# A change to a kernel

A Trainium2 kernel in Tile. Each change is traced through the code before it is run; then its result is given, and at the end why.

## The inputs

From the reference program:

~~~python
D_MODEL = 1024
BATCH = 1
SEQ = 1024
DEPTH = 2
N_A_LAYERS = DEPTH // 2
N_B_LAYERS = DEPTH - N_A_LAYERS
CONV_WIDTH = 31
FOX_HEADS = 16
FOX_HEAD_DIM = D_MODEL // FOX_HEADS
MEM_LEN = 256
MEM_HEADS = 4
MEM_HEAD_DIM = D_MODEL // MEM_HEADS
D_FF = 4 * D_MODEL
Q_BLOCK = 128
RMS_EPS = 1e-6
LN_EPS = 1e-5
kernel_name = "yoco_conformer_fox_hybrid"
_drawn_inputs = setup_inputs
def setup_inputs(seed: int = 0) -> dict:
    key = jax.random.key(seed)
    ks = iter(jax.random.split(key, 40))
    def nrm(shape, scale):
        return jax.random.normal(next(ks), shape, jnp.float32) * scale
    def gain(shape):
        return 1.0 + nrm(shape, 0.05)
    D = D_MODEL
    return {
        "x": nrm((BATCH, SEQ, D), 1.0),
        "mem": nrm((BATCH, MEM_LEN, D), 1.0),
        "norm_mix_g": gain((DEPTH, D)),
        "norm_mem_g": gain((DEPTH, D)),
        "norm_memsrc_g": gain((DEPTH, D)),
        "norm_ff_g": gain((DEPTH, D)),
        "mem_wq": nrm((DEPTH, D, D), D ** -0.5),
        "mem_wk": nrm((DEPTH, D, D), D ** -0.5),
        "mem_wv": nrm((DEPTH, D, D), D ** -0.5),
        "mem_wo": nrm((DEPTH, D, D), 0.5 * D ** -0.5),
        "ff_w1": nrm((DEPTH, D, D_FF), D ** -0.5),
        "ff_w2": nrm((DEPTH, D_FF, D), 0.5 * D_FF ** -0.5),
        "conv_pw1_w": nrm((N_A_LAYERS, D, 2 * D), D ** -0.5),
        "conv_pw1_b": nrm((N_A_LAYERS, 2 * D), 0.02),
        "conv_dw_w": nrm((N_A_LAYERS, CONV_WIDTH, D), CONV_WIDTH ** -0.5),
        "conv_dw_b": nrm((N_A_LAYERS, D), 0.02),
        "conv_ln_g": gain((N_A_LAYERS, D)),
        "conv_ln_b": nrm((N_A_LAYERS, D), 0.02),
        "conv_pw2_w": nrm((N_A_LAYERS, D, D), 0.5 * D ** -0.5),
        "conv_pw2_b": nrm((N_A_LAYERS, D), 0.02),
        "kv_norm_g": gain((D,)),
        "kvf_w": nrm((D, 2 * D + FOX_HEADS), D ** -0.5),
        "fgate_b": 3.0 + nrm((FOX_HEADS,), 0.5),
        "fox_wq": nrm((N_B_LAYERS, D, D), D ** -0.5),
        "fox_wo": nrm((N_B_LAYERS, D, D), 0.5 * D ** -0.5),
        "final_norm_g": gain((D,)),
    }
def setup_inputs(seed=0):
    import zlib
    import numpy as np
    out = dict(_drawn_inputs(seed))
    spreads = {}
    factors = {'norm_mix_g': 3.057,
     'norm_mem_g': 8.0,
     'norm_memsrc_g': 8.0,
     'conv_pw1_b': 7.631,
     'conv_dw_b': 4.435,
     'conv_ln_g': 3.036,
     'conv_ln_b': 8.0,
     'kv_norm_g': 6.351}
    for name, (base, spread) in spreads.items():
        noise = np.random.default_rng([zlib.crc32(name.encode()), seed]).standard_normal(out[name].shape)
        drawn = base * np.exp(spread * noise) if base else spread * noise
        out[name] = __import__('jax').numpy.asarray(drawn.astype(out[name].dtype))
    for name, factor in factors.items():
        out[name] = (out[name] * factor).astype(out[name].dtype)
    return out
~~~

## The kernel

This version passes the check below. Parts that the changes do not touch are left out, as marked.

~~~python
import math
from contextlib import ExitStack, contextmanager
from functools import partial
from collections import defaultdict
from itertools import chain
import concourse.bass as bass
import concourse.tile as tile
from concourse import mybir
from concourse._compat import with_exitstack
from concourse.masks import make_causal_mask, make_identity
F32 = mybir.dt.float32
F32R = mybir.dt.float32r
AF = mybir.ActivationFunctionType
ALU = mybir.AluOpType
AX = mybir.AxisListType
PSUM = bass.MemoryType.PSUM
P = 128
D = 1024
S = 1024
NCH = D // P
HALF = 512
MEM = 256
MEM_HEADS = 4
FF = 4096
FFC = 1024
HEADS = 16
HD = 64
TAPS = 31
PAD = TAPS - 1
SMALL_FIRST = 4000
# ... lines 31 to 42 stand in the diff
COLS = {}
_n = 0
for _name, _w in (
    ("mix0", 8), ("mix1", 8), ("mem0", 8), ("mem1", 8), ("src0", 8), ("src1", 8),
    ("ff0", 8), ("ff1", 8), ("kv", 8), ("final", 8),
    ("pw1_b", 16), ("dw_b", 8), ("ln_g", 8), ("ln_b", 8), ("pw2_b", 8), ("dw_w", 8 * TAPS),
):
    COLS[_name] = _n
    _n += _w
NCOLS = _n
class Halves:
    def __init__(self, pool):
        self.tiles = [
            [pool.tile([P, HALF], F32, name=f"x{c}{t}") for t in range(2)] for c in range(NCH)
        ]
    def __getitem__(self, index):
        _, c, sl = index
        t = sl.start // HALF
        return self.tiles[c][t][:, sl.start - t * HALF : sl.stop - t * HALF]
@with_exitstack
def trunk(ctx, tc, a, out):
    nc = tc.nc
    act, dve, pool, pe = nc.scalar, nc.vector, nc.gpsimd, nc.tensor
    const = ctx.enter_context(tc.tile_pool(name="const", bufs=1))
    wp = ctx.enter_context(tc.tile_pool(name="w", bufs=2))
    dram = ctx.enter_context(tc.tile_pool(name="dram", bufs=1, space=bass.MemoryType.DRAM))
# ... lines 69 to 81 left out
    def in_order():
        traced = nc.cur_bb.bb.instructions
        last = traced[-1]
        yield
        start = next(k for k in reversed(range(len(traced))) if traced[k] is last) + 1
        before = {}
        for i in traced[start:]:
            if i.engine in before:
                tc.add_manual_dep(
                    i, before[i.engine],
                    mybir.DependencyInfo(mybir.DependencyClass.NoSync, mybir.DependencyReason.DATA),
                    reason="in order",
                )
            before[i.engine] = i.name
    xpool = ExitStack()
# ... lines 97 to 99 left out
    def load_x(x, src, sl):
        for c in range(NCH):
            nc.sync.dma_start(x[:, c, sl], src[:, c, sl])
    X = open_x()
    hpool = None
    nrm = ctx.enter_context(tc.tile_pool(name="nrm", bufs=2))
    shift(nrm)
    ps = ctx.enter_context(tc.tile_pool(name="ps", bufs=2, space=PSUM))
    def bank(p):
        return p.tile([P, HALF], F32, name="mm", tag="mm")
    def banks(n):
        return tc.tile_pool(name="pm", bufs=n, space=PSUM)
    def split(hi, lo, src, sub=None):
        act.copy(hi, src)
        (sub or dve).tensor_tensor(lo, src, hi.bitcast(F32), op=ALU.subtract)
    def token_mean(acc):
        m = bank(ps)[:, : acc.shape[-1] // P]
# ... lines 117 to 119 left out
    def spread(v):
        nb = v.shape[-1]
        r = bank(ps)
        with tc.high_priority(offset=SMALL_FIRST):
# ... lines 124 to 129 left out
    def sum_of_squares(chunks):
        n = chunks[0].shape[-1]
        acc = nrm.tile([P, HALF], F32, name="acc", tag="t", bufs=4)[:, :n]
        for c, ch in enumerate(chunks):
            if c == 0:
                act.activation(acc, ch, AF.Square)
            else:
                sq = nrm.tile([P, HALF], F32, name="t", tag="t", bufs=4)[:, :n]
                act.activation(sq, ch, AF.Square)
                dve.tensor_tensor(acc, acc, sq, op=ALU.add)
        return acc
    def inverse_rms(chunks, eps):
        acc = sum_of_squares(chunks)
        with tc.high_priority(offset=SMALL_FIRST):
            return rms_of_sums(acc, eps)
    def rms_of_sums(acc, eps):
        m = token_mean(acc)
        nb = m.shape[-1]
        v = nrm.tile([P, 4], F32, name="v")[:, :nb]
        dve.tensor_scalar(v, m, eps, None, op0=ALU.add)
        r = nrm.tile([P, 4], F32, name="r")[:, :nb]
        pool.tensor_tensor(r, v, mhalf[:, :nb], op=ALU.pow)
        return r
    def by_coming(sl):
        return [X[:, c, sl] for c in ((0, 1, 4, 5, 2, 3, 6, 7) if sl.start == 0 else (0, 1, 4, 5, 6, 7, 2, 3))]
    def rmsnorm_split(tiles, chunks, gain=None, coming=None):
        rb = spread(inverse_rms(coming or chunks, RMS_EPS))
        n = chunks[0].shape[-1]
        for c, ch in enumerate(chunks):
            t = nrm.tile([P, HALF], F32, name="h", tag="t", bufs=4)[:, :n]
            if gain:
                dve.scalar_tensor_tensor(t, ch, col(gain, c), rb, op0=ALU.mult, op1=ALU.mult)
            else:
                dve.tensor_tensor(t, ch, rb, op=ALU.mult)
            split(*tiles[c], t)
    @contextmanager
    def operand_pool():
        nonlocal hpool
        with tc.tile_pool(name="h", bufs=1, reuse_waits="tile") as hpool:
# ... lines 169 to 171 left out
    def normalize(hs, gain, sl):
        rmsnorm_split(
            [[y[:, sl] for y in h] for h in hs], [X[:, c, sl] for c in range(NCH)], gain, by_coming(sl)
        )
    def normalized(gain=None):
        hs = operands()
        for sl in HALVES:
            normalize(hs, gain, sl)
        return hs
    def weights(src, gain=None):
        n = src.shape[-1]
        raw = wp.tile([P, NCH, P], F32, name="raw", tag="raw", bufs=2)[:, :, :n]
        nc.sync.dma_start(raw, src)
# ... lines 185 to 187 left out
        wh = wp.tile([P, NCH, P], F32R, name="wh", tag="wh")[:, :, :n]
        wl = wp.tile([P, NCH, P], F32R, name="wl", tag="wl")[:, :, :n]
        split(wh, wl, raw)
        return wh, wl
    def passes(a, b):
        return ((a[0], b[0]),) if len(a) == 1 else ((a[1], b[0]), (a[0], b[1]), (a[0], b[0]))
    def product(out_ps, terms):
        terms = [p for t in terms for p in passes(*t)]
        for i, (x, y) in enumerate(terms):
            pe.matmul(out_ps, x, y, start=i == 0, stop=i == len(terms) - 1)
# ... lines 198 to 201 left out
    def linear(pm, get, n, hs, evac, sls=HALVES):
        for m in range(n):
            w = get(m)
            for sl in sls:
                t = bank(pm)
                product(t, by_weights(w, hs, sl))
                evac(m, sl, t)
    def linear_by_halves(pm, get, n, hs, evac):
        for sl in HALVES:
            linear(pm, get, n, hs, evac, (sl,))
    def add_to_x(m, sl, t):
        dve.tensor_tensor(X[:, m, sl], t, X[:, m, sl], op=ALU.add)
    def conv_layer(pm, prep):
        with tc.tile_pool(name="conv", bufs=2) as cp:
            for sl in HALVES:
                next(prep)
                load_x(X, a["xT"], sl)
# ... lines 219 to 223 left out
            def layer_norm(s, acc):
                nm = nrm.tile([P, 4], F32, name="nm")
# ... lines 226 to 228 left out
                C = [X[:, m, HALVES[s]] for m in range(NCH)]
                for c in C:
                    dve.tensor_tensor(c, c, nmb, op=ALU.add)
                rb = spread(inverse_rms(C, LN_EPS))
                for m, c in enumerate(C):
                    dve.tensor_tensor(c, c, rb, op=ALU.mult)
                    act.activation(c, c, AF.Silu, bias=col("ln_b", m), scale=col("ln_g", m))
                    split(*(y.rearrange("p (n s) -> p s n", s=2)[:, s, :] for y in ss[m]), c)
            def add_x(m, sl, t):
                x = nrm.tile([P, HALF], F32, name="x", tag="t", bufs=4)
                nc.sync.dma_start(x, a["xT"][:, m, sl])
                dve.scalar_tensor_tensor(
                    X[:, m, sl], t, col("pw2_b", m), x, op0=ALU.add, op1=ALU.add
# ... lines 242 to 273 left out
    def gated_unit(pm, cp, m, ws, hs, u, sl):
        sg = cp.tile([P, HALF], F32, name="sg")
        for j, w in zip((1, 0), ws):
# ... lines 277 to 280 left out
            else:
                dve.scalar_tensor_tensor(
                    u[:, :, sl.start // 2 : sl.stop // 2],
                    t.rearrange("p (n s) -> p s n", s=2), col("pw1_b", m),
                    sg.rearrange("p (n s) -> p s n", s=2), op0=ALU.add, op1=ALU.mult,
                )
    def tap_sums(cp):
        n = TAPS // 2
        w = par[:, COLS["dw_w"] : COLS["dw_w"] + NCH * TAPS].rearrange("p (m t) -> p m t", m=NCH)
        sums = cp.tile([P, NCH, n + 1], F32, name="sums", bufs=1)
        dve.tensor_copy(sums[:, :, n : n + 1], w[:, :, 2 * n :])
        two = w[:, :, : 2 * n].rearrange("p m (t s) -> p m t s", s=2)
        dve.tensor_tensor(sums[:, :, :n], two[:, :, :, 0], two[:, :, :, 1], op=ALU.add)
        return sums
    def convolve(cp, m, u, sums):
# ... lines 296 to 299 left out
        dve.tensor_tensor(d0, even[:, : n + k], odd[:, : n + k], op=ALU.subtract)
        dve.tensor_tensor(d1, even[:, 1 : n + k], odd[:, : n + k - 1], op=ALU.subtract)
        both = cp.tile([P, n], F32, name="both")
        dve.tensor_scalar(
            both, odd[:, :n], sums[:, 0:1], col("dw_b", m), op0=ALU.mult, op1=ALU.add
        )
        for j in range(1, k + 1):
            dve.scalar_tensor_tensor(
                both, odd[:, j : j + n], sums[:, j : j + 1], both, op0=ALU.mult, op1=ALU.add
            )
        out = [X[:, m, sl] for sl in HALVES]
        for s, d, taps in ((0, d0, k + 1), (1, d1, k)):
            y = both
            for j in range(taps):
                w = col("dw_w", m * TAPS + 2 * j + s)
                dve.scalar_tensor_tensor(
                    out[s], d[:, j : j + n], w, y, op0=ALU.mult, op1=ALU.add
                )
                y = out[s]
    mats = [
        (
            dram.tile([P, NCH, D], F32, name=f"mqk{layer}"),
            dram.tile([NCH, P, NCH, P], F32, name=f"mvo{layer}"),
        )
        for layer in range(2)
# ... lines 325 to 327 left out
    def prep_pools(n):
        with tc.tile_pool(name="prep", bufs=2) as pp, tc.tile_pool(name="pps", bufs=n, space=PSUM) as pq:
            yield pp, pq
    def memory_matrices(pp, pq, layer):
        wq, wk, wv, wo = (a[f"mem_{n}{layer}"] for n in ("wq", "wk", "wv", "wo"))
        ad, vd = mats[layer]
        def get(src):
            raw = pp.tile([P, NCH, P], F32, name="praw", bufs=3)
            nc.sync.dma_start(raw, src)
            return raw
        mem = pp.tile([P, NCH, MEM], F32, name="mem", bufs=1)
        nc.sync.dma_start(mem, a["memT"])
        if layer == 0:
            r = inverse_rms([mem[:, c, :] for c in range(NCH)], RMS_EPS)
# ... lines 342 to 344 left out
        for c in range(NCH):
            act.activation(mem[:, c, :], mem[:, c, :], AF.Copy, scale=col(f"src{layer}", c))
        for h in range(MEM_HEADS):
            kv = []
            for w, n in ((wk, "kt"), (wv, "vt")):
                t = bank(pq).rearrange("p (c m) -> p c m", c=2)
                for c in range(2):
                    x = get(w[2 * h + c])
                    product(t[:, c, :], [((x[:, k, :],), (mem[:, k, :],)) for k in range(NCH)])
                o = pp.tile([P, 2, MEM], F32, name=n, bufs=1)
                if w is wk:
                    if layer == h == 0:
                        dve.tensor_copy(rt, r)
                        dve.tensor_copy(rs, spread(r))
                    rb = mem_r[1].unsqueeze(1).to_broadcast([P, 2, MEM])
                    with tc.high_priority(offset=SMALL_FIRST):
                        dve.tensor_tensor(o, t, rb, op=ALU.mult)
                else:
                    act.copy(o, t)
# ... lines 364 to 366 left out
            for j in range(2):
                x = get(wq[h, j])
                for g in range(2):
                    t = bank(pq).rearrange("p (f m) -> p f m", f=2)
                    o = pp.tile([P, 4, P], F32, name="o").rearrange("p (f b) n -> p f (b n)", f=2)
                    for f in range(2):
# ... lines 373 to 375 left out
                        gain = col(f"mem{layer}", 4 * j + 2 * g + f)
# ... lines 377 to 381 left out
            for j in range(2):
                x = get(wo[h, j])
                for mc in range(2):
                    t = bank(pq)
# ... lines 386 to 401 left out
    def mem_attention(layer):
        ad, vd = mats[layer]
        with (
            operand_pool(),
            banks(4) as pm,
            tc.tile_pool(name="mps", bufs=2, space=PSUM) as pq,
            tc.tile_pool(name="mp", bufs=1) as pp,
            tc.tile_pool(name="mt", bufs=2) as tp,
        ):
            A = operands()
            for c in range(NCH):
                raw = wp.tile([P, NCH, P], F32, name="raw", tag="raw", bufs=2)
                nc.sync.dma_start(raw.rearrange("p k n -> p (k n)"), ad[:, c, :])
                split(*A[c], raw.rearrange("p k n -> p (k n)"))
            def scores(xs, sc, blk):
                scale = sc[:, blk : blk + 1]
                for g in range(2):
                    s = bank(pm)
                    product(s, [
                        (
                            [x[:, blk * P : (blk + 1) * P] for x in xs[k]],
                            [y[:, g * HALF : (g + 1) * HALF] for y in A[k]],
# ... lines 424 to 426 left out
                    p = tp.tile([P, HALF], F32, name="p", bufs=3)
                    mx = tp.tile([P, 2], F32, name="mx")
                    dve.reduce_max(mx, s.rearrange("p (h m) -> p h m", h=2), axis=AX.X)
# ... lines 430 to 442 left out
            def transposed(pt, blk, g, p):
                t = bank(pq)
                for i in range(4):
                    pe.transpose(t[:, i * P : (i + 1) * P], p[:, i * P : (i + 1) * P], ident)
                split(
# ... lines 448 to 450 left out
            late = None
            for sl in HALVES:
                sc = tp.tile([P, 16], F32, name="sc")[:, :4]
                r = inverse_rms([X[:, c, sl] for c in range(NCH)], RMS_EPS)
                dve.tensor_scalar(sc, r, 1.0 / math.sqrt(D // MEM_HEADS), None, op0=ALU.mult)
                pt = [pp.tile([P, NCH, HALF], F32R, name=f"pt{x}") for x in "hl"]
                probs = [[x[:, k, :] for x in pt] for k in range(NCH)]
                xs = [[pp.tile([P, HALF], F32R, name=f"xs{x}{c}") for x in "hl"] for c in range(NCH)]
                for c in range(NCH):
                    split(*xs[c], X[:, c, sl])
                for blk in range(4):
                    for g, p in scores(xs, sc, blk):
                        if late:
                            transposed(*late)
                        late = pt, blk, g, p
                early = [(weights(vd[m]), bank(pm)) for m in range(2)]
                half = HALF // 2
                for w, t in early:
                    product(t[:, :half], by_weights(w, probs, slice(0, half)))
                transposed(*late)
                late = None
                for m in range(NCH):
                    w, t = early[m] if m < len(early) else (weights(vd[m]), bank(pq))
                    rest = slice(half if m < len(early) else 0, HALF)
                    product(t[:, rest], by_weights(w, probs, rest))
                    add_to_x(m, sl, t)
    def mlp(layer, copy=None):
# ... lines 478 to 489 stand in the diff
            tc.tile_pool(name="ops", bufs=14, reuse_waits="tile") as op,
            tc.tile_pool(name="mw", bufs=2, reuse_waits="tile") as pw,
            banks(6) as pm,
        ):
# ... lines 494 to 499 stand in the diff
                else:
                    src = w2[(g - UP) // 4, g % 4 + 4 * j]
                r = pw.tile([P, NCH, P], F32, name=f"r{j}")
                nc.sync.dma_start(r, src)
                for i in range(2):
                    raws[g, f"b{i + 1}{j + 1}"] = r[:, 4 * i : 4 * i + 4, :]
            def combine(g, name):
                x, y = {"t1": ("b12", "b11"), "t2": ("b22", "t1"), "t3": ("b22", "b12"), "t4": ("b21", "t2")}[name]
# ... lines 508 to 518 stand in the diff
                    (g, b, x, (g, c), pm)
                    for b, x, c in (("b11", "a11", "c11"), ("b21", "a12", "c11"), ("b12", "a11", "c12"), ("b22", "a12", "c12"))
                ]
            for g in (1, 0):
                for b, x, c in (("b11", "a21", "c21"), ("b12", "a21", "c22"), ("b21", "a22", "c21"), ("b22", "a22", "c22")):
                    if g:
                        again[len(steps)] = {"b11": 4, "b21": 5, "b12": 6, "b22": 7}[b]
                    steps.append((g, b, x, (g, c), pm if g else ps))
# ... lines 527 to 534 stand in the diff
                before[n].append(partial(f, *args))
            def at_end(n, f, *args):
                after[n].append(partial(f, *args))
# ... lines 538 to 549 stand in the diff
                for out, x1, op_, x2 in (
                    (z, y, ALU.add, z), (y, a11, ALU.subtract, y), (a11, z, ALU.subtract, a11), (a12, a12, ALU.subtract, a11),
# ... lines 552 to 563 stand in the diff
                second["rb"] = spread(second["r"])
            def open_operand(x):
                acts[x] = operand()[0]
# ... lines 567 to 598 stand in the diff
                xpool = ExitStack()
                up_tiles.append(up_pool.enter_context(
                    tc.tile_pool(name="mu", bufs=16, side="right", reuse_waits="tile")
                ))
            def squared_relu(v, src=None):
                act.activation(v, v if src is None else src, AF.Relu)
                act.activation(v, v, AF.Square)
# ... lines 606 to 675 stand in the diff
                X = open_x()
                for g in range(4):
                    for c, t in ((g, 0), (g + 4, 0), (g + 4, 1), (g, 1)):
                        nc.sync.dma_start(X[:, c, HALVES[t]], xs[:, c, HALVES[t]])
            inner = {}
            def load_inner(f, x):
                inner[f, x], ts = operand()
                for j, t in enumerate(ts):
                    k = slice(4 * f + 2 * j, 4 * f + 2 * j + 2)
                    if x in SPLIT_FIRST:
                        for i in range(2):
                            nc.sync.dma_start(t[:, i].bitcast(F32), ud[x][:, i, k, :])
# ... lines 688 to 767 stand in the diff
        od = dram.tile([NCH, P, S], F32, name="od")
        w = weights(a["wk"][0], gain="kv")
        hs = normalized()
        xpool.close()
        xpool = ExitStack()
        with (
            tc.tile_pool(name="fa", bufs=2) as bp,
            tc.tile_pool(name="fs", bufs=2, space=PSUM) as p2,
            banks(4) as pm,
        ):
            mask = bp.tile([P, P], F32, name="mask", bufs=1)
            make_causal_mask(nc, mask, mask_val=-1e30)
            maskr, identr = (bp.tile([P, P], F32R, name=n, bufs=1) for n in ("maskr", "identr"))
            dve.tensor_copy(maskr, mask)
            dve.tensor_copy(identr, ident)
            tiles = {}
            project = projections(bp, w, hs, tiles)
            gates = forget_gates(bp, hs, cd)
            next(gates)
            while len(tiles) < 2:
                next(project)
                next(gates, None)
            late = []
            def run(late):
                later = []
                for n, f in late:
# ... lines 794 to 800 left out
            for head in range(HEADS):
                cj = bp.tile([P, S], F32, name="cj")
                nc.sync.dma_start(cj, cd[head : head + 1, :].to_broadcast([P, S]))
                for b in range(8):
                    while head not in tiles:
                        next(project)
                    x = attention_scores(bp, p2, tiles[head], head, b, cj, identr, maskr)
                    late.append((DELAYS[0], partial(attention_transposes, bp, pm, tiles[head], head, b, x, od)))
                    late = run(late)
                    for _ in range(3):
                        next(project, None)
            while late:
                late = run(late)
        hs = operands()
        for m in range(NCH):
            for sl in HALVES:
                o = nrm.tile([P, HALF], F32, name="o", tag="t", bufs=4)
                nc.sync.dma_start(o, od[m, :, sl])
                split(*(x[:, sl] for x in hs[m]), o)
        X = open_x()
        for sl in HALVES:
            load_x(X, xd, sl)
        with banks(6) as pm:
            linear_by_halves(pm, lambda m: weights(a["fox_wo"][m]), NCH, hs, add_to_x)
    def forget_gates(bp, hs, cd):
# ... lines 826 to 828 left out
        z, e, w = (bp.tile([P, S], F32, name="x", bufs=DELAYS[0] + 1)[:HEADS, :] for _ in range(3))
        cn = bp.tile([P, S], F32, name="cj")[:HEADS, :]
        for sl in HALVES:
            t = bank(ps)[:HEADS, :]
            product(t, by_weights(wf, hs, sl))
            dve.tensor_scalar(z[:, sl], t, fb[:, 0:1], None, op0=ALU.add)
# ... lines 835 to 839 left out
        dve.tensor_scalar(w, e, 1.0, None, op0=ALU.add)
        yield
        dve.scalar_tensor_tensor(e, w, -1.0, e, op0=ALU.add, op1=ALU.subtract)
# ... lines 843 to 848 left out
        dve.tensor_tensor(cn, cn, e, op=ALU.subtract)
        yield
        dve.scalar_tensor_tensor(z, z, 0.0, cn, op0=ALU.min, op1=ALU.subtract)
        yield
        dve.tensor_tensor_scan(cn, z, z, 0.0, op0=ALU.add, op1=ALU.bypass)
        nc.sync.dma_start(cd, cn)
    def projections(bp, w, hs, tiles):
        late = []
        parts = ((a["wk"], "kv", put_keys), (a["fox_wq"], "mix1", put_queries), (a["wv"], "kv", put_values))
        order = [(pair, *p) for pair in range(NCH) for p in parts]
        for j, (pair, _, _, put) in enumerate(order):
            if put is put_keys:
                ks = [bp.tile([P, S], F32R, name=f"kh{i}") for i in range(2)]
                kl = [bp.tile([P, S], F32R, name=f"kl{i}", tag="kl", bufs=3) for i in range(2)]
                for i, (_, other) in enumerate(ROWS):
# ... lines 864 to 868 left out
            if j + 1 < len(order):
                p, src, gain, _ = order[j + 1]
                ahead = weights(src[p], gain=gain)
            for sl in HALVES:
                t = bank(ps)
                terms = [p for x in by_weights(w, hs, sl) for p in passes(*x)]
                for n, (x, y) in enumerate(terms):
                    pe.matmul(t, x, y, start=n == 0, stop=n == len(terms) - 1)
                    if n == 8 and late:
                        late.pop()()
# ... lines 879 to 881 left out
                if f:
                    late.append(f)
            if put is put_queries:
# ... lines 885 to 887 left out
        late.pop()()
    def put_keys(bp, sl, t, ks, kl):
        for i, (mine, other) in enumerate(ROWS):
            split(ks[i][mine, sl], kl[i][mine, sl], t[mine, :])
            nc.sync.dma_start(ks[i][other, sl].bitcast(F32), ks[i][mine, sl].bitcast(F32))
    def put_queries(bp, sl, t, qs):
        q = bp.tile([P, HALF], F32, name="q", tag="qv")
        act.activation(q, t, AF.Copy, scale=1.0 / math.sqrt(HD))
        for i, (mine, other) in enumerate(ROWS):
            split(qs[i][mine, sl], qs[i][other, sl], q[mine, :])
    def put_values(bp, sl, t, vs):
        v = bp.tile([P, HALF], F32, name="v", tag="qv")
        act.copy(v, t)
        def transposed():
            t = bank(ps)
            for j in range(4):
                pe.transpose(t[:, j * P : (j + 1) * P], v[:, j * P : (j + 1) * P], ident)
            t4 = t.rearrange("p (b h d) -> p b h d", b=4, h=2)
            for i in range(2):
                o = vs[i][:, sl.start // P : sl.stop // P, :]
                split(o[:, :, :HD], o[:, :, HD:], t4[:, :, i, :])
        return transposed
    def attention_scores(bp, p2, tiles, head, b, cj, identr, maskr):
        kh, kl, qs, _, _ = tiles
# ... lines 912 to 915 left out
        for j in range(0, n, HALF):
            sl = slice(j, min(j + HALF, n))
            last = sl.stop == n
            s = bank(p2)[:, : sl.stop - j]
            pe.matmul(s, qb, kl[:, sl], start=True, stop=False)
            pe.matmul(s, qb, kh[:, sl], start=False, stop=not last)
            if last:
                pe.matmul(s[:, b * P - j :], identr, maskr, start=False, stop=True)
            m = bp.tile([P, 1], F32, name=f"mx{j}")
            dve.tensor_tensor_reduce(x[:, sl], s, cj[:, sl], 1.0, mx, ALU.subtract, ALU.max, m)
# ... lines 926 to 936 left out
    def attention_transposes(bp, pm, tiles, head, b, x, od):
        _, _, _, vs, groups = tiles
        qi = b % 2
        nk = 2 * (b // 2) + 2
        if qi == 0:
            groups[b] = [
                [bp.tile([P, 4, 2 * P], F32R, name=f"pt{x}", bufs=3) for x in "hl"] for _ in range(0, nk, 4)
            ]
        pts = groups[b - qi]
        for g, pt in enumerate(pts):
# ... lines 947 to 949 left out
            t = bank(pm)
# ... lines 951 to 954 left out
            split(*(y[dst] for y in pt), t[:, : w * P].rearrange("p (k q) -> p k q", k=w))
        if qi:
            return partial(attention_output, bp, pm, vs, pts, nk, head, b, od)
    def attention_output(bp, pm, vs, pts, nk, head, b, od):
        o = bank(pm)[:, : 2 * P]
# ... lines 960 to 965 left out
        act.copy(ol, o[HD:, :])
        dve.tensor_tensor(ol, o[:HD, :], ol, op=ALU.add)
# ... lines 968 to 975 left out
    mlp(0, copy=xd)
# ... lines 977 to 980 left out
    for sl in HALVES:
        rb = spread(inverse_rms(by_coming(sl), RMS_EPS))
# ... lines 983 to 1044 left out
~~~

## The check

Each version is built for the chip and then run in the instruction-level simulator with its race detector on. The run must end, and the outputs must be finite and agree with the reference within bounds. A version can fail by a data race, a semaphore race, a deadlock, NaN or inf, wrong values, a read of memory that it has not written, or a refusal by the build. The simulator fills memory that was never written with NaN and refuses most reads of bytes that still belong to an earlier tile. Tile gives a tile its slot at its first write; tiles of one tag take their slots in the order in which the code first writes them, while other ready work may be reordered; a deadlock over slots is found when the kernel is built.

## Change 1, to the kernel above

~~~diff
--- before.py
+++ after.py
@@ -31,12 +31,12 @@
 PROJECT_STEPS = 3
 DELAYS = (3, 1)
 HALVES = (slice(0, HALF), slice(HALF, S))
-SEVEN = ("a11", "a12", "s2", "s3", "s1", "a22", "s4")
-SEVEN_LAST = ("a11", "a12", "s2", "s1", "s4", "s3", "a22")
+SEVEN = ("a11", "a12", "s2", "s1", "s4", "s3", "a22")
+SEVEN_TURN = ("a11", "a12", "s2", "s3", "s1", "a22", "s4")
 WEIGHT = {"a11": "b11", "a12": "b21", "s2": "t2", "s3": "t3", "s1": "t1", "a22": "t4", "s4": "b22"}
 SUM = {"a11": 0, "a12": 0, "s2": 1, "s3": 1, "a22": 1, "s1": 2, "s4": 2}
-SPLIT_FIRST = ("a11", "a22")
-AHEAD = 5
+SPLIT_FIRST = ("a11", "a12")
+AHEAD = 4
 ROWS = ((slice(0, HD), slice(HD, P)), (slice(HD, P), slice(0, HD)))
 RMS_EPS = 1e-6
 LN_EPS = 1e-5
@@ -478,12 +478,12 @@
         nonlocal X, xpool
         w1, w2 = a[f"ff_w1{layer}"], a[f"ff_w2{layer}"]
         xs = dram.tile([P, NCH, S], F32, name=f"xs{layer}")
+        UP = FF // 256
         ud = {
-            x: dram.tile([P, 2, FF // 256, HALF] if x in SPLIT_FIRST else [P, FF // 256, HALF], F32, name=f"u{x}{layer}")
+            x: dram.tile([P, 2, UP, HALF] if x in SPLIT_FIRST else [P, UP, HALF], F32, name=f"u{x}{layer}")
             for x in SEVEN
         }
-        UP = FF // 256
-        raws, fetched, sums, acts, u, firsts = {}, {}, {}, {}, {}, {}
+        raws, highs, fetched, sums, acts, u, firsts = {}, {}, {}, {}, {}, {}, {}
         before, after = defaultdict(list), defaultdict(list)
         tags = ("wh", "wl", "raw")
         with (
@@ -494,6 +494,8 @@
             def operand():
                 ts = [op.tile([P, 2, 2, HALF], F32R, name="op") for _ in range(2)]
                 return [(t[:, 0, i, :], t[:, 1, i, :]) for t in ts for i in range(2)], ts
+            def low(lo, src, hi):
+                dve.tensor_tensor(lo, src, hi.bitcast(F32), op=ALU.subtract)
             def load_raw(g, j):
                 if g < UP:
                     src = w1[g // 4 * 8 + g % 4 + 4 * j]
@@ -508,11 +510,13 @@
                 t = raws[g, "b12"] if name == "t3" else pw.tile([P, 4, P], F32, name="t", bufs=5)
                 pool.tensor_tensor(t, raws[g, x], raws[g, y], op=ALU.subtract)
                 raws[g, name] = t
-            def fetch(n):
-                g, name = steps[n][:2]
-                w = wp.tile([P, NCH, P], F32R, name="w", tag=tags[len(fetched) % 3], bufs=2)
-                split(w[:, :4, :], w[:, 4:, :], raws[g, name])
-                fetched[n] = w[:, :4, :], w[:, 4:, :]
+            def fetch_high(n):
+                w = wp.tile([P, NCH, P], F32R, name="w", tag=tags[len(highs) % 3], bufs=2)
+                highs[n] = w[:, :4, :], w[:, 4:, :]
+                act.copy(highs[n][0], raws[steps[n][:2]])
+            def fetch_low(n):
+                hi, lo = fetched[n] = highs[n]
+                low(lo, raws[steps[n][:2]], hi)
             steps, again = [], {}
             for g in range(2):
                 steps += [
@@ -527,8 +531,9 @@
             base = {}
             for g in range(2, 2 * UP, 2):
                 base[g] = len(steps)
-                for x in SEVEN if g + 2 < 2 * UP else SEVEN_LAST:
+                for x in SEVEN if g + 2 != UP else SEVEN_TURN:
                     steps += [(g + i, WEIGHT[x], x, (g + i, SUM[x]), pm) for i in range(2)]
+            end = base[2 * UP - 2] + 14
             fetches = [n for n in range(len(steps)) if n not in again]
             last_of = {s[3]: n for n, s in enumerate(steps)}
             def at(n, f, *args):
@@ -538,12 +543,15 @@
             def store_x(t):
                 for c in range(NCH):
                     nc.sync.dma_start(xs[:, c, HALVES[t]], X[:, c, HALVES[t]])
-            def normalized_chunk(c, t, rb, names):
+            def normalized(c, t, rb, names):
                 for k, x in zip((c, c + 4), names):
                     v = X[:, k, HALVES[t]]
                     dve.scalar_tensor_tensor(v, v, col(f"ff{layer}", k), rb, op0=ALU.mult, op1=ALU.mult)
+                    act.copy(acts[x][c][0], v)
+            def lows(c, t, names):
                 for k, x in zip((c, c + 4), names):
-                    split(*acts[x][c], X[:, k, HALVES[t]])
+                    hi, lo = acts[x][c]
+                    low(lo, X[:, k, HALVES[t]], hi)
             second = {}
             def sum_second(c):
                 (a11, y), (a12, z) = ([X[:, k, sl] for sl in HALVES] for k in (c, c + 4))
@@ -552,12 +560,21 @@
                 ):
                     pool.tensor_tensor(out, x1, x2, op=op_)
             def chunk_second(c):
-                normalized_chunk(c, 1, second["rb"], ("a21", "a22"))
-                sum_second(c)
-            def split_sums(c, names):
+                if c < 4:
+                    normalized(c, 1, second["rb"], ("a21", "a22"))
+                if c:
+                    lows(c - 1, 1, ("a21", "a22"))
+                    sum_second(c - 1)
+            def place(x, c):
+                k, t = {"s1": (c + 4, 1), "s3": (c, 1), "s2": (c, 0), "s4": (c + 4, 0)}[x]
+                return X[:, k, HALVES[t]]
+            def highs_of_sums(c, names):
                 for x in names:
-                    k, t = {"s1": (c + 4, 1), "s3": (c, 1), "s2": (c, 0), "s4": (c + 4, 0)}[x]
-                    split(*acts[x][c], X[:, k, HALVES[t]])
+                    act.copy(acts[x][c][0], place(x, c))
+            def lows_of_sums(c, names):
+                for x in names:
+                    hi, lo = acts[x][c]
+                    low(lo, place(x, c), hi)
             def mean_second():
                 second["r"] = rms_of_sums(second["acc"], RMS_EPS)
             def spread_second():
@@ -567,32 +584,35 @@
             at_end(0, mean_second)
             at_end(1, spread_second)
             at(1, store_x, 1)
+            for c in range(5):
+                at(2 + c, chunk_second, c)
             for c in range(4):
-                at(2 + c, chunk_second, c)
-                at(6 + c, split_sums, c, ("s2", "s3", "s1"))
+                at(6 + c, highs_of_sums, c, ("s2", "s3", "s1"))
+                at(7 + c, lows_of_sums, c, ("s2", "s3", "s1"))
             at(14, open_operand, "s4")
             for c in range(4):
-                at(14 + c // 2, split_sums, c, ("s4",))
-            at(3, load_raw, 2, 0)
+                at(14 + c // 2, highs_of_sums, c, ("s4",))
+                at(15, lows_of_sums, c, ("s4",))
+            at(2, load_raw, 2, 0)
             at(3, load_raw, 2, 1)
-            at(11, load_raw, 3, 0)
-            at(11, load_raw, 3, 1)
+            at(10, load_raw, 3, 0)
+            at(10, load_raw, 3, 1)
             for g, b in base.items():
+                late = g == UP
                 if g > 2:
                     for i in range(2):
                         at(b - 13, load_raw, g + i, 0)
-                        at(b - 5, load_raw, g + i, 1)
+                        at(b - 6 + i + 2 * late, load_raw, g + i, 1)
                 for i in range(2):
                     for t in ("t1", "t2"):
-                        at(b - 4, combine, g + i, t)
-                    at(b - 2, combine, g + i, "t3")
-                at(b - 2, combine, g, "t4")
-                at(b, combine, g + 1, "t4")
-            up_pool = ExitStack()
+                        at(b - 4 + late, combine, g + i, t)
+                    at(b - 1, combine, g + i, "t3")
+                at(b, combine, g, "t4")
+                at(b + 1, combine, g + 1, "t4")
+            up_pool, up_tiles = ExitStack(), []
             def tile_of(g, x):
                 u[g, x] = up_tiles[0].tile([P, HALF], F32, name="u")
                 return u[g, x]
-            up_tiles = []
             def open_up():
                 nonlocal xpool
                 xpool.close()
@@ -606,70 +626,91 @@
             def rows(n):
                 g, _, x, key, _ = steps[n]
                 t = sums[key]
+                m = u.get((g, "a21"))
                 if x == "a11":
                     act.copy(tile_of(g, "a21"), t)
-                    return
-                m = u[g, "a21"]
+                elif x == "a12":
+                    act.activation(tile_of(g, "a11"), t, AF.Relu)
+                else:
+                    q = {"s2": "a12", "s4": "a12", "s3": "a22", "s1": "a22", "a22": "a21"}[x]
+                    v = u.get((g, q))
+                    if v is None:
+                        dve.tensor_tensor(tile_of(g, q), t, m, op=ALU.add)
+                    else:
+                        dve.tensor_tensor(v, t, v, op=ALU.add)
+            def squares(n):
+                g, _, x, key, _ = steps[n]
+                order = [s[2] for s in steps[base[g - g % 2] : base[g - g % 2] + 14 : 2]]
                 if x == "a12":
-                    squared_relu(tile_of(g, "a11"), t)
-                elif x in ("s2", "s3"):
-                    dve.tensor_tensor(tile_of(g, {"s2": "a12", "s3": "a22"}[x]), t, m, op=ALU.add)
-                else:
-                    v = {"s1": u[g, "a22"], "a22": m, "s4": u[g, "a12"]}[x]
-                    dve.tensor_tensor(v, t, v, op=ALU.add)
-                    squared_relu(v)
+                    act.activation(u[g, "a11"], u[g, "a11"], AF.Square)
+                elif x in ("s4", "a22", max(("s1", "s3"), key=order.index)):
+                    squared_relu(u[g, {"s4": "a12", "a22": "a21"}.get(x, "a22")])
             def store(g, x):
                 nc.sync.dma_start(ud[x][:, g, :], u.pop((g, x)))
-            def store_split(g, x):
-                v = u[g, x]
-                parts = [up_tiles[0].tile([P, HALF], F32R, name="u") for _ in range(2)]
-                split(*parts, v)
-                for i, y in enumerate(parts):
+            parts = {}
+            def high_inner(g, x):
+                parts[g, x] = [up_tiles[0].tile([P, HALF], F32R, name="u") for _ in range(2)]
+                act.copy(parts[g, x][0], u[g, x])
+            def low_inner(g, x):
+                hi, lo = parts.pop((g, x))
+                low(lo, u[g, x], hi)
+                for i, y in enumerate((hi, lo)):
                     nc.sync.dma_start(ud[x][:, i, g, :], y.bitcast(F32))
-            def inner_sums(g, names, eng=None):
-                eng = eng or pool
+            def split_inner_at(n, g, x):
+                at(n, high_inner, g, x)
+                at(n + 1, low_inner, g, x)
+            def inner_sums(g, names, eng):
                 for x in names:
                     x1, op_, x2 = {
                         "s1": ("a21", ALU.add, "a22"), "s2": ("s1", ALU.subtract, "a11"),
                         "s3": ("a11", ALU.subtract, "a21"), "s4": ("a12", ALU.subtract, "s2"),
                     }[x]
+                    y1, y2 = u[g, x1], u[g, x2]
                     if x == "s3":
-                        u[g, "s3"] = u[g, "a21"]
-                    out = u[g, "s3"] if x == "s3" else tile_of(g, x)
-                    eng.tensor_tensor(out, u[g, x1], u[g, x2], op=op_)
+                        u[g, x] = u[g, "a21"]
+                    else:
+                        tile_of(g, x)
+                    eng.tensor_tensor(u[g, x], y1, y2, op=op_)
             def store_rest(g):
-                for x in SEVEN:
-                    if x not in SPLIT_FIRST:
-                        store(g, x)
-            ALL = ("s1", "s2", "s3", "s4")
-            def first_outputs(keys):
-                for g, c in keys:
-                    squared_relu(tile_of(g, "a" + c[1:]), sums[g, c])
+                for x in ("a22", "s1", "s2", "s3", "s4"):
+                    store(g, x)
+            def first_outputs(g, names, square):
+                for c in names:
+                    x = "a" + c[1:]
+                    if square:
+                        act.activation(u[g, x], u[g, x], AF.Square)
+                    else:
+                        act.activation(tile_of(g, x), sums[g, c], AF.Relu)
+            NEW = ("s1", "s2", "s3", "s4")
             at_end(15, open_up)
-            at_end(15, first_outputs, [(0, "c11"), (0, "c12")])
-            at(16, first_outputs, [(1, "c11"), (1, "c12")])
-            at(17, first_outputs, [(1, "c21"), (1, "c22")])
-            at(18, first_outputs, [(0, "c21"), (0, "c22")])
-            for i, g in enumerate((1, 0)):
-                at(18 + i, inner_sums, g, ALL)
-                for x in SPLIT_FIRST:
-                    at(19 + i, store_split, g, x)
-                at(20 + 2 * i, store_rest, g)
+            at_end(15, first_outputs, 0, ("c11", "c12"), False)
+            at(16, first_outputs, 1, ("c11", "c12"), False)
+            at(16, first_outputs, 1, ("c21", "c22"), False)
+            at(17, first_outputs, 1, ("c11", "c12", "c21", "c22"), True)
+            at(18, first_outputs, 0, ("c21", "c22"), False)
+            at(18, first_outputs, 0, ("c11", "c12", "c21", "c22"), True)
+            for g, n in ((1, 18), (0, 22)):
+                at(n, inner_sums, g, NEW, pool)
+                at(n + 2 + (g == 0), store_rest, g)
+                for i, x in enumerate(SPLIT_FIRST):
+                    split_inner_at(23 + i + 2 * (g == 0), g, x)
             for g, b in base.items():
                 if g >= UP:
                     continue
+                last = g + 2 == UP
                 for i in range(2):
-                    for k in range(len(SEVEN)):
-                        at_end(b + 2 * k + i, rows, b + 2 * k + i)
-                    at(b + 5 + i, store_split, g + i, "a11")
-                    at(b + 10 + i, store_split, g + i, "a22")
-                    if g + 2 < UP:
-                        at(b + 14 + i, inner_sums, g + i, ALL)
-                        at(b + 16 + 2 * i, store_rest, g + i)
+                    for n in range(b + i, b + 14, 2):
+                        at(n + 1, rows, n)
+                        at_end(n + 1, squares, n)
+                    split_inner_at(b + 5 + i, g + i, "a11")
+                    split_inner_at(b + (11 if not last else 15) + i, g + i, "a12")
+                    if not last:
+                        at(b + 15 + i, inner_sums, g + i, NEW, pool)
+                        at(b + 17 + 2 * i, store_rest, g + i)
                     else:
-                        at(b + 12 + i, inner_sums, g + i, ALL[:3], dve)
-                        at(b + 14, inner_sums, g + i, ALL[3:], dve)
-                        at(b + 14, store_rest, g + i)
+                        at(b + 13 + i, inner_sums, g + i, NEW[:3], dve)
+                        at(b + 16, inner_sums, g + i, NEW[3:], dve)
+                        at(b + 16, store_rest, g + i)
             def reload_x():
                 nonlocal X
                 up_pool.close()
@@ -688,80 +729,108 @@
                     else:
                         nc.sync.dma_start(t[:, 1].bitcast(F32), ud[x][:, k, :])
                         inner[f, x, j] = t
-            def split_inner(f, x, j):
+            def high_of_inner(f, x, j):
                 t = inner[f, x, j]
-                split(t[:, 0], t[:, 1], t[:, 1].bitcast(F32))
-            def add_first(g, t=None):
+                act.copy(t[:, 0], t[:, 1].bitcast(F32))
+            def low_of_inner(f, x, j):
+                t = inner[f, x, j]
+                low(t[:, 1], t[:, 1].bitcast(F32), t[:, 0])
+            def add_first(g):
                 for c, h in ((g + 4, 0), (g + 4, 1), (g, 1)):
                     c = X[:, c, HALVES[h]]
                     pool.tensor_tensor(c, c, firsts[g], op=ALU.add)
             def copy_first(g, n):
                 firsts[g] = nrm.tile([P, HALF], F32, name="m", tag="t", bufs=4)
                 act.copy(firsts[g], sums[steps[n][3]])
-            done = defaultdict(int)
             def add_rows(n):
                 g, _, x, key, _ = steps[n]
                 f, g = (g - UP) // 4, g % 4
-                for c, h in {
-                    "a12": ((g, 0),), "s2": ((g + 4, 0),), "s3": ((g + 4, 1),), "s1": ((g + 4, 1),),
-                    "a22": ((g, 1),), "s4": ((g + 4, 0),),
-                }[x]:
-                    v = X[:, c, HALVES[h]]
-                    dve.tensor_tensor(v, sums[key], v, op=ALU.add)
-                    done[f, c, h] += 1
-                    if f == 3 and done[f, c, h] == (2 if c >= 4 else 1) and copy is not None:
-                        nc.sync.dma_start(copy[:, c, HALVES[h]], v)
+                c, h = {
+                    "a12": (g, 0), "s2": (g + 4, 0), "s3": (g + 4, 1), "s1": (g + 4, 1), "a22": (g, 1), "s4": (g + 4, 0),
+                }[x]
+                v = X[:, c, HALVES[h]]
+                dve.tensor_tensor(v, sums[key], v, op=ALU.add)
+                if f == 3 and copy is not None and x in ("a12", "s4", "s3", "a22"):
+                    nc.sync.dma_start(copy[:, c, HALVES[h]], v)
             for f in range(4):
                 lb = base[UP + 4 * f - 2]
-                for k, x in enumerate(SEVEN):
+                for k, x in enumerate(SEVEN if f else SEVEN_TURN):
                     at(lb + 2 * k + 2, load_inner, f, x)
-                for x, ns in (("a12", (6, 8)), ("s2", (9, 11)), ("s3", (12, 14)), ("s1", (16, 18)), ("s4", (20, 22))):
+                for x, ns in (("s2", (8, 10)), ("s1", (12, 13)), ("s4", (16, 17)), ("s3", (19, 20)), ("a22", (22, 23))):
                     for j, n in enumerate(ns):
-                        at(lb + n, split_inner, f, x, j)
+                        at(lb + n, high_of_inner, f, x, j)
+                        at(lb + n + 1, low_of_inner, f, x, j)
             b = base[UP]
-            at(b + 1, reload_x)
+            at(b + 2, reload_x)
             for n in range(b, len(steps)):
                 g, x = steps[n][0], steps[n][2]
                 late = 2 if g < UP + 2 else 0
                 if x == "a11":
-                    at_end(n, copy_first, g % 4, n)
-                    at_end(n + late, add_first, g % 4)
+                    at(n + 1, copy_first, g % 4, n)
+                    at(n + 1 + late, add_first, g % 4)
                 else:
-                    at_end(n + late if x == "a12" else n, add_rows, n)
+                    at(n + 1 + (late if x == "a12" else 0), add_rows, n)
+            accs, squared = {}, {}
+            def square(c, t):
+                q = nrm.tile([P, HALF], F32, name="sq", tag="t", bufs=4)
+                act.activation(q, X[:, c, HALVES[t]], AF.Square)
+                if t in accs:
+                    squared[c, t] = q
+                else:
+                    accs[t] = q
+            def add_square(c, t):
+                if (c, t) in squared:
+                    dve.tensor_tensor(accs[t], accs[t], squared[c, t], op=ALU.add)
+            def mean_first():
+                second["r"] = rms_of_sums(accs[0], RMS_EPS)
+            b = end - 14
+            for t, c, n in (
+                (0, 0, 1), (0, 4, 2), (0, 1, 3), (0, 5, 4), (0, 2, 5), (0, 3, 6), (1, 0, 7), (1, 1, 7), (1, 4, 8), (1, 5, 9),
+                (0, 6, 9), (0, 7, 10), (1, 6, 11), (1, 7, 12), (1, 2, 13), (1, 3, 14),
+            ):
+                at(b + n, square, c, t)
+                at(b + n + (n < 9), add_square, c, t)
+            at_end(b + 10, mean_first)
+            at_end(b + 11, spread_second)
             with in_order():
+                store_x(0)
                 for g in range(2):
                     for j in range(2):
                         load_raw(g, j)
-                store_x(0)
                 rb = spread(rms_of_sums(sum_of_squares([X[:, c, HALVES[0]] for c in range(NCH)]), RMS_EPS))
                 for x in ("a11", "a12", "a21", "a22", "s2", "s3", "s1"):
                     open_operand(x)
-                for c in range(4):
-                    normalized_chunk(c, 0, rb, ("a11", "a12"))
+                for c in range(5):
+                    if c < 4:
+                        normalized(c, 0, rb, ("a11", "a12"))
+                    if c:
+                        lows(c - 1, 0, ("a11", "a12"))
                 for n in fetches[:AHEAD]:
-                    fetch(n)
+                    fetch_high(n)
+                    fetch_low(n)
                 second["acc"] = sum_of_squares([X[:, c, HALVES[1]] for c in range(NCH)])
-                for n, (g, _, x, key, p) in enumerate(steps):
+                for n in range(len(steps) + 1):
                     for f in before[n]:
                         f()
-                    while len(fetched) < len(fetches) and fetches[len(fetched)] <= n + AHEAD:
-                        fetch(fetches[len(fetched)])
-                    first = key not in sums
-                    if first:
-                        sums[key] = bank(p)
-                    if g < UP:
-                        ops = acts[x]
-                    else:
-                        ops = inner[(g - UP) // 4, x]
-                    w = fetched[again.get(n, n)]
-                    terms = [q for k in range(4) for q in passes([y[:, k, :] for y in w], ops[k])]
-                    for i, (y, z) in enumerate(terms):
-                        pe.matmul(
-                            sums[key], y, z, start=first and i == 0,
-                            stop=n == last_of[key] and i == len(terms) - 1, skip_group_check=True,
-                        )
+                    for m, done, f in ((n + AHEAD + 1, highs, fetch_high), (n + AHEAD, fetched, fetch_low)):
+                        while len(done) < len(fetches) and fetches[len(done)] <= m:
+                            f(fetches[len(done)])
+                    if n < len(steps):
+                        g, _, x, key, p = steps[n]
+                        first = key not in sums
+                        if first:
+                            sums[key] = bank(p)
+                        ops = acts[x] if g < UP else inner[(g - UP) // 4, x]
+                        w = fetched[again.get(n, n)]
+                        terms = [q for k in range(4) for q in passes([y[:, k, :] for y in w], ops[k])]
+                        for i, (y, z) in enumerate(terms):
+                            pe.matmul(
+                                sums[key], y, z, start=first and i == 0,
+                                stop=n == last_of[key] and i == len(terms) - 1, skip_group_check=True,
+                            )
                     for f in after[n]:
                         f()
+        return second["rb"], accs[1]
     def fox_layer(xd):
         nonlocal X, xpool
         cd = dram.tile([HEADS, S], F32, name="cd")
~~~

### Trace

1. The hunks, in diff order.
 - Constants: `SEVEN` is reordered, `SEVEN_TURN` is new, `SPLIT_FIRST` becomes a11/a12, `AHEAD` becomes 4.
 - `ud` takes its extra dimension from the new `SPLIT_FIRST`.
 - `fetch` is split into `fetch_high` (ACT) and `fetch_low` (DVE); tags wh/wl/raw have 2 slots each.
 - `normalized`/`lows` and `highs_of_sums`/`lows_of_sums` replace whole splits.
 - Raw loads and `combine` move (pool `mw`: r0 and r1 with 2 slots, t with 5).
 - `rows`/`squares`, `high_inner`/`low_inner`, `inner_sums` and `store_rest` move (tag "u" of pool `mu`, `bufs=16`).
 - The inner halves are split by `high_of_inner` and `low_of_inner`.
 - `square`, `add_square` and `mean_first` are added (tag "t", 4 slots; `ps` banks).
 - The main loop runs one index further and `mlp` returns two values.

2. Do the reordered products still give the right sums? In `SEVEN`, s2 makes a12 = key1 + m. s1 finds no a22 tile and writes key2 + m. s4 adds key2 to a12, s3 adds key1 (s2+s3) to a22, and a22 adds key1 to m. The totals equal those of the old order. `SEVEN_TURN` (g=14) is that old order. `squares` picks the later of s1 and s3. `rows(b)` runs in `before[b+1]`, ahead of step b+2, which accumulates on that bank again. The values hold.

3. Weight slots: at n, highs reach step n+5, so six tiles cover n..n+5, which is three tags times two. Steps 8 to 11 reuse fetched 4..7. At n=10, position 11 (step 15) needs position 5, which step 10 reads. That matmul is emitted later but needs nothing after the ACT copy, so there is no cycle.

4. Raw slots: `at(3, load_raw, 2, 1)` needs r1 of g=1, last read by `fetch_low(7)` at n=3, emitted just after. That DVE read does not depend on the SP load. Loads at 10 wait for lows at n=10 and 11 in the same way. For later pairs r0 is reloaded at b+1, after t4(g+1), which is registered first; r1 is reloaded at b+8 and b+9, after the t3 lows at b+6 and b+7 (in the `SEVEN_TURN` pair at b+10 and b+11, after the s4 lows at b+8 and b+9). Tag t holds t1,t2,t1,t2,t4 = 5 at b; t2(g) is free after the low at n=b, before t4(g+1) at b+1. These fit.

5. Inner loads: for f=0, s4 loads at lb+14, its highs come at 16 and 17, and its use is at lb+22. For f≥1, a22 loads at lb+14, lows end at 24, use is at lb+26. Each writer precedes its reader. The split layout matches a11 and a12 in both `low_inner` and `load_inner`.

6. Tail squares: chunk (6,0) is final by `add_rows` in `before[b+9]`, registered before `square` there. (3,1) is final at b+14, which the extra trip runs. Tag "t" peaks at accs[0], accs[1] and one square = 3, within its 4 slots, with `add_square` registered ahead of the next `square`. The printed callers need not use the return.

7. Tag "u" with 16 slots: does the start-up fit? A slot is taken at the first write, so the lo tile of `high_inner` counts only from `low_inner`. Live tiles, with base[2]=16:
 - end of 15: a11(0), a12(0): 2.
 - 16: a11, a12, a21, a22 of g=1: 6.
 - 17: `rows(16)` a21(2): 7.
 - 18: a21(0), a22(0): 9; `inner_sums(1)` adds s1, s2, s4: 12; a21(3): 13.
 - 19: a11(2): 14.
 - 20: `store_rest(1)` releases a22, s1, s2, s3 (the a21 tile), s4: 9; a11(3): 10.
 - 21: a12(2): 11; hi(2,a11): 12.
 - 22: `inner_sums(0)` is registered first, s1, s2, s4: 15; `low_inner(2,a11)` writes lo: 16, then its two DMAs release two: 14; `rows(21)` a12(3): 15; `high_inner(3,a11)`: 16.

8. Next trip, n=23. `split_inner_at(23 + i + 2 * (g == 0), g, x)` for g=1, i=0 puts `high_inner(1, "a11")` in `before[23]`. That call is registered ahead of the base loop's entries, so it comes before `low_inner(3, a11)`. It needs a seventeenth slot.
 The sixteen are: g=0: a11, a12, s3 (a21), a22, s1, s2, s4 (7); g=1: a11, a12 (2); g=2: a21, a11, a12 (3); g=3: a21, a11, a12 (3); hi(3,a11) (1).

9. Could one be released by other work?
 - g=0: a22 and s1..s4 are released by `store_rest(0)`, at n + 2 + 1 = 25. Its SP DMAs follow, by `in_order`, the DMAs of `low_inner(3,a11)` at 23. Those need lo(3,a11), a "u" tile first written after hi(1,a11), so it too waits for a slot.
 - hi(3,a11) goes only after that same DMA.
 - a11(0) and a12(0) are read by splits at 25 to 27; a11(1) and a12(1) by lows at 24 and 25, after the blocked ACT copy.
 - The g=2 and g=3 tiles are read by `inner_sums` at 31 and 32, or by rows and splits after 23.
 Every release stands behind the blocked write, through the tag's order or an engine's `in_order` edge. Reordering cannot help, since the edges fix ACT, DVE and SP order.

10. Is it only the start? In steady state `inner_sums` of the previous pair runs at b+1 and b+2, and that pair's a11 and a12 are already split, so their last read is there. At b+2 the count is at most 16, falling at b+3. Only start-up, where g=0 and g=1 keep a11 and a12 for splits at 23 to 27 beside g=0's set of sums, goes over.

11. Weighing: products, weights, raws, inner loads and tail squares close. The "u" count reaches 17 against `bufs=16`, with each release behind the waiting write. That does not depend on timing. The forecast is a slot deadlock found when the kernel is built, at the first write of the hi tile for (1, a11).

Verdict before the run: it deadlocks (chance of passing: 8 in 100).

### Result

The version deadlocked.

~~~text
DeadlockException: Deadlock detected!
Tile u_5535 (needed by I-5537, InstTensorCopy from kernel.py::653) is waiting for a slot of tag 'u' (without tag= or offset=, a tile's tag is its name) of pool 'mu' (bufs=16); all of that tag's slots are held by u_5351, u_5353, u_5357, u_5359, u_5391, u_5409, u_5411, u_5424, u_5441, u_5464, u_5483, u_5504, u_5506, u_5509, u_5514, u_5516.
If the tiles on a line above must be live at the same time, raise bufs= for their tag or give some of them another tag.
  line 1109, in kernel: with tile.TileContext(nc) as tc:
~~~

## Trying a fix

Steps 7 to 9 found it: the sixteen holders in the message are the tiles of step 8, and u_5535 is the hi tile of (1, a11). Splitting g=1 early frees slots; delaying only that write would leave `rows(22)` as the seventeenth.

~~~diff
--- before.py
+++ after.py
@@ -694,5 +694,5 @@
                 at(n + 2 + (g == 0), store_rest, g)
                 for i, x in enumerate(SPLIT_FIRST):
-                    split_inner_at(23 + i + 2 * (g == 0), g, x)
+                    split_inner_at((25 if g == 0 else 20) + i, g, x)
             for g, b in base.items():
                 if g >= UP:
@@ -704,5 +704,5 @@
                         at_end(n + 1, squares, n)
                     split_inner_at(b + 5 + i, g + i, "a11")
-                    split_inner_at(b + (11 if not last else 15) + i, g + i, "a12")
+                    split_inner_at(b + (11 if not last else 14) + i, g + i, "a12")
                     if not last:
                         at(b + 15 + i, inner_sums, g + i, NEW, pool)
~~~

The g=1 splits now follow `store_rest(1)`. The count ends index 22 at 14, touches 16 at lo(3,a11), and falls to 10 at `store_rest(0)`. No slack remains there. The second edit removes a possible hidden fault: `low_inner(15, "a12")` ran at base[14]+17, one index after `reload_x` closed the pool. Its source is squared by the end of index base[14]+14, so an earlier split is valid. Left-out lines remain a risk. Chance of passing: 80 in 100.

The patched version passed the check.

The build no longer deadlocks and the simulated run passes; the patched version was not run on a chip. The first edit cures the shortage without adding more order than needed, and leaves no spare slot at lo(3,a11). It gives up the change's later placing of the g=1 splits, at 23 to 25. The second edit mends the other place, the last pair's a12 split, but no run tested it alone, so its need is not proven.

## Why change 1 failed

The stated Tile rule decides the case: tiles of one tag are first written in code order, so a first write may wait for a release that the code places after it only where that release does not itself depend on the waiting write, on a later first write of the same tag, or on work that an `in_order` edge holds behind either. Here every release did. Before the change, `store_split` made, filled and stored both halves in one call, at 19 for g=1 and at 20 for g=0. Those slots came free before the next pair's tiles piled up.

On a chip. The build stops while the instructions are being ordered, so no program exists and nothing reaches a chip.

The trace in hindsight. The forecast was right. Steps 7 and 8 decided it with their counts, and step 9 holds. One place was missed: `split_inner_at(b + (11 if not last else 15) + i, ...)` with i=1 puts the low half of (UP - 1, a12) one index after `reload_x` calls `up_pool.close()`, so its lo tile would be first written after its pool closed. That is a likely second fault, never run alone. The patched version registers that low ahead of `reload_x` at the same index.

To carry over. When splits of stored tiles are delayed or cut into a high and a low half, count the tag's live tiles in registration order through start-up, where the first pair's tiles overlap the next pair's. Check also that the last half comes before the pool is closed.
